# A change to a kernel

A Trainium2 kernel in Tile. Each change is traced through the code before it is run; then its result is given, and at the end why.

## The inputs

From the reference program:

~~~python
D_MODEL = 1024
BATCH = 1
SEQ = 128
DEPTH = 1
DEC_BATCH = 1
DEC_SEQ = 1024
PAST_LEN = 128
GRID_W = 64
MIX_WIDTH = D_MODEL
LRU_WIDTH = MIX_WIDTH // 2
LRU_BLOCKS = 8
LRU_BLOCK_W = LRU_WIDTH // LRU_BLOCKS
LRU_CONV_WIDTH = 4
LRU_CONV_PAD_LEFT = 2
LRU_C = 8.0
RET_WIDTH = MIX_WIDTH - LRU_WIDTH
RET_HEADS = 4
RET_HEAD_DIM = RET_WIDTH // RET_HEADS
RET_CHUNK = 128
IN_WIDTH = 2 * LRU_WIDTH + 4 * RET_WIDTH
FFN_HIDDEN = ((8 * D_MODEL // 3 + 127) // 128) * 128
FFN_CONV_WIDTH = 3
N_MOD = 6
EPS = 1e-6
kernel_name = 'hymba_rglru_retention_convffn_dit_step'
~~~

The reference program's inputs, by name, type and shape:

~~~text
x_prompt: float32 [1, 128, 1024]
x_sample: float32 [1, 1024, 1024]
state_lru_fw: float32 [1, 1, 512]
state_lru_bw: float32 [1, 1, 512]
state_ret_fw: float32 [1, 1, 4, 128, 128]
state_ret_bw: float32 [1, 1, 4, 128, 128]
c: float32 [1, 1024]
c_ctx: float32 [1024]
norm1_w: float32 [1, 1024]
w_mod: float32 [1, 1024, 6144]
b_mod: float32 [1, 6144]
w_in: float32 [1, 1024, 3072]
lru_conv_w: float32 [1, 4, 512]
lru_conv_b: float32 [1, 512]
lru_wa_fw: float32 [1, 8, 64, 64]
lru_ba_fw: float32 [1, 512]
lru_wx_fw: float32 [1, 8, 64, 64]
lru_bx_fw: float32 [1, 512]
lru_lambda_fw: float32 [1, 512]
lru_wa_bw: float32 [1, 8, 64, 64]
lru_ba_bw: float32 [1, 512]
lru_wx_bw: float32 [1, 8, 64, 64]
lru_bx_bw: float32 [1, 512]
lru_lambda_bw: float32 [1, 512]
ret_decay_fw: float32 [1, 4]
ret_decay_bw: float32 [1, 4]
ret_gn_w: float32 [1, 512]
w_out: float32 [1, 1024, 1024]
norm2_w: float32 [1, 1024]
ffn_w_gate: float32 [1, 1024, 2816]
ffn_w_up: float32 [1, 1024, 2816]
ffn_conv_w: float32 [1, 3, 3, 2816]
ffn_conv_b: float32 [1, 2816]
ffn_w_down: float32 [1, 2816, 1024]
final_norm_w: float32 [1024]
~~~

## The kernel

This version passes the check below. Parts that the changes do not touch are left out, as marked.

~~~python
import numpy as np
import concourse.bass as bass
import concourse.tile as tile
from concourse import mybir
F32 = mybir.dt.float32
F32R = mybir.dt.float32r
BF16 = mybir.dt.bfloat16
AF = mybir.ActivationFunctionType
ALU = mybir.AluOpType
MUL, ADD, SUB = ALU.mult, ALU.add, ALU.subtract
D = 1024
T = 1152
NB = 3
BW = 384
NT = 9
KD = 8
LW = 512
FH = 2816
NF = 22
EPS = 1e-6
U = T
HW = U + 16
EV, A0, AD, ND2 = 150, 4, 8, 4
P_N1, P_N2, P_CW, P_CB, P_GB, P_LAM, P_H0, P_GN = 0, 8, 16, 32, 36, 52, 385, 68
P_BM, P_FW, P_FB, P_NE, P_DL, P_C, P_BG = 72, 104, 302, 324, 352, 353, 369
NP = 393
SEQ = ('c1 m0 p0 x0 h0 m1 x1 h1 m2 x2 w1 c0 m3 x3 m4 x4 w2 m5 x5 l0 m6 x6 w3 p1 m7 x7 | '
       'y0 s0 t1 y1 s1 t2 l1 y2 s2 t3 y3 s3 t4 y4 s4 t5 y5 s5 t6 y6 s6 t7 y7 s7 t8 t0')
WARM, NU, CD = 4, 14, 1
PIN0 = True
PIN1 = False
PINH = True
PINS = False
G0 = 0
ND = (0, 6)
CPIN = ()
M0 = 9
FB = (6, 0, 1)
EXTRA = ((4, 'l', 0), (20, 'g', 0))
PA, PB = (), ()
PINL = True
PRE = (10, 300, 100)
PM = [(m, k) for m in (1, 2, 3) for k in range(0, 8, 2)]
TORD = (1, 2, 3, 0, 4, 5, 6, 7, 8)
ORDER = ("R0 L0 R0 L0 R0 L0 R0 R0 R1 L1 L0 R1 R0 L1 L1 R1 R1 R1 R1 L2 "
         "R2 L1 R2 L2 R2 R3 L2 R2 R2 R2 R3 L3 R3 R3 L3 R3 L3 R3 L2 L3")
FIRST = (0, 12, 16, 8)
class Rot:
    def __init__(self, views):
        self.v, self.i = views, -1
    def __call__(self):
        self.i += 1
        return self.v[self.i % len(self.v)]
def body(tc, I, O):
    nc = tc.nc
    V, S, G, PE, Q = nc.vector, nc.scalar, nc.gpsimd, nc.tensor, nc.sync
    from contextlib import ExitStack
    ctx = ExitStack()
    with ctx:
        cp_ = ctx.enter_context(tc.tile_pool(name="cst", bufs=1))
        wp = ctx.enter_context(tc.tile_pool(name="wp", bufs=1))
        hp = ctx.enter_context(tc.tile_pool(name="hp", bufs=16))
        pp = ctx.enter_context(tc.tile_pool(name="pp", bufs=1, space=bass.MemoryType.PSUM))
        dp = ctx.enter_context(tc.tile_pool(name="dp", bufs=1, space=bass.MemoryType.DRAM))
        ps = pp.tile([128, 8, 512], F32, name="ps")
        ysc = dp.tile([NT, KD, 128, 128], F32, name="ysc")
        x2sc = dp.tile([NT, 128, D], F32, name="x2sc")
        rvec = dp.tile([2, 4, 128], F32, name="rvec")
        tvec = dp.tile([4, 256], F32, name="tvec")
        mrow = dp.tile([2, 2, D], F32, name="mrow")
        hsc = dp.tile([6, 128, D], F32, name="hsc")
        asc = dp.tile([NF, 128, T], F32, name="asc")
        def new(n):
            uid[0] += 1
            return cp_.tile([128, n], F32, name="c%d" % uid[0])
        uid = [0]
        ident, par = new(128), new(NP)
        Ac2, Bc2 = new(16), new(16)
        stat, mh = new(32), new(8)
        nlru, b1c, gcol = new(8), new(16), new(16)
        def wr():
            return wp.tile([128, 1024], F32, name="wr", tag="wr", bufs=4)
        def wh():
            return wp.tile([128, 1024], F32R, name="wh", tag="wh", bufs=3)
        def wl():
            return wp.tile([128, 1024], F32R, name="wl", tag="wl", bufs=3)
        def wg():
            return wp.tile([128, 1024], F32, name="wg", tag="g", bufs=2)
        def wt():
            return wp.tile([128, 1024], F32, name="wt", tag="wt", bufs=2)
        def ht_(n=U, dt=F32R, name="h", h0=0):
            return hp.tile([128, HW], dt, name=name, tag="h")[:, h0:h0 + n]
        pj = tc.tile_pool(name="pj", bufs=1)
        pq = pj.__enter__()
        def u_(name, n=U, dt=F32):
            return pq.tile([128, n], dt, name=name, tag="u", bufs=NU)
        def t_(name, n, bufs):
            return pq.tile([128, n], F32, name=name, tag=name, bufs=bufs)
        Ac1, Bc1, rcol, ecol, negsp, halfsp, mc = (
            t_(n, w, 1) for n, w in (("Ac1", 16), ("Bc1", 16), ("rcol", 28), ("ecol", 28), ("negsp", 8), ("halfsp", 8), ("mc", 64)))
        def pc(o, n=1):
            return par[:, o:o + n]
        hh = [ht_(U + 2, name="hh", h0=HW - U - 2) for _ in range(KD)]
        hl = [ht_(U + 2, name="hl", h0=HW - U - 2) for _ in range(KD)]
        def b3(v):
            return v.rearrange("p (b n) -> p b n", b=NB)
        def psg(b0):
            return ps[:, b0:b0 + NB, 0:BW]
        gb = Rot([0, 3])
        sbk = Rot([6, 7])
        def mm(out, l, r, start, stop):
            PE.matmul(out, l, r, start=start, stop=stop, skip_group_check=True)
        after, last_load = None, [None]
        def prep(src, n=1024, new=None):
            with tc.high_priority(offset=PREP):
                raw, h, l = (a()[:, :n] for a in new or (wr, wh, wl))
                with tc.issue_after(after) if after else ExitStack():
                    last_load[0] = Q.dma_start(raw, src)
                S.activation(h, raw, AF.Copy)
                G.tensor_tensor(l, raw, h.bitcast(F32), SUB)
            return h, l
        def cols(b, shift):
            return slice(b * BW, (b + 1) * BW) if not shift else slice(0 if b == 0 else 2 + b * BW, 2 + (b + 1) * BW)
        def gemm_T(b0, w, xh, xl, shift=False):
            h, l = (a.rearrange("p (k m) -> p k m", m=128) for a in w)
            nk = len(xh)
            for k in range(nk):
                for i, (a, x) in enumerate(((h, xh), (h, xl), (l, xh))):
                    for b in range(NB):
                        o = slice(2 if shift and b else 0, BW + 2 if shift else BW)
                        mm(ps[:, b0 + b, o], a[:, k, :], x[k][:, cols(b, shift)],
                           k == 0 and i == 0, k == nk - 1 and i == 2)
        def mj():
            return pq.tile([128, D], BF16, name="mj")
        def order():
            return tc.issue_after(after) if after else ExitStack()
        def crow_load(c):
            with order():
                ld = Q.dma_start(crow[c], I["crow"][:, c * D:(c + 1) * D].to_broadcast([128, D]))
            S.activation(crow[c], crow[c], AF.Silu)
            return ld
        xs, xb, msc, msh = {}, {}, {}, {}
        def x_load(k):
            xs[k] = u_("xs")[:, BW:]
            with order():
                return Q.dma_start(xs[k], I["xt"][k, :, BW:])
        def y_load(k):
            xb[k] = t_(*YT[k])
            with order():
                return Q.dma_start(xb[k], I["xt"][k, :, :BW])
        def mod_load(k):
            msc[k] = wg() if k % 2 else wr()
            with order():
                return Q.dma_start(msc[k], I["wm"][0, k])
        def shift_load(k):
            msh[k] = wr()
            with order():
                return Q.dma_start(msh[k], I["wms"][k])
        def tok_load(t):
            raw = wg()
            with order():
                ld = Q.dma_start(raw, I["x"][t * 128:(t + 1) * 128])
            S.activation(raw, raw, AF.Square, accum_out=stat[:, t:t + 1])
            return ld
        def par_load(i):
            with order():
                return Q.dma_start(ident, I["ident"]) if i else Q.dma_start(par, I["par"])
        YT = [(n, BW, c) for n, c in (("kb", 2), ("qf", 1), ("qb", 1), ("am", 1), ("kb", 2), ("qf", 1), ("qb", 1), ("am", 1))]
# ... lines 169 to 178 left out
        PREP = 0
        wf, wf0, wx = [], [], []
        def wf_load(p, v=slice(0, D)):
            if v.start == 0:
                wf0.append(u_("wraw")[:, :D])
            with order():
                return Q.dma_start(wf0[p][:, v], I["wfirst"][p, :, v])
        def half_load(i):
            return wf_load(0, slice(i * 512, (i + 1) * 512))
        def wf_prep(k):
            p, v = k // 2, slice(k % 2 * 512, (k % 2 + 1) * 512)
            if k % 2 == 0:
                wf.append((wh(), wl()) if p < 3 else (u_("wf", D, F32R), u_("wf", D, F32R)))
            h, l = (a[:, v] for a in wf[p])
            S.activation(h, wf0[p][:, v], AF.Copy)
            tc.keep_in_program_order(V.tensor_tensor(l, wf0[p][:, v], h.bitcast(F32), SUB))
        def wl_load(i):
            raw = wr()
            wx.append(raw)
            with order():
                return Q.dma_start(raw, I["win"][EXTRA[i][0]])
        def wx_prep(i):
            h, l = u_("wf", D, F32R), u_("wf", D, F32R)
            wf.append((h, l))
            S.activation(h, wx[i], AF.Copy)
            tc.keep_in_program_order(V.tensor_tensor(l, wx[i], h.bitcast(F32), SUB))
        def loads(seq):
            nonlocal after
            for a in seq.split():
                ld = {"w": wf_load, "m": mod_load, "s": shift_load, "x": x_load, "y": y_load, "c": crow_load,
                      "p": par_load, "l": wl_load, "h": half_load, "t": tok_load}[a[0]](int(a[1])) or last_load[0]
                after = ld.ins
# ... lines 211 to 236 left out
        def cond(v, k):
            return v.rearrange("p (c k) -> p c k", c=2)[:, :, k]
# ... lines 239 to 252 left out
        SS = u_("ss")
        def scale(k, c, pin=False):
            mod_dot(Ac1, k, msc[k], crow, mj(), pin, cs=(c,), pool=(0,) if k in PA else ())
            a = Ac1[:, 8 * c + k:8 * c + k + 1]
            S.activation(a, a, AF.Identity, bias=nb[:, k:k + 1], scale=pc(P_N1 + k))
        def shift(k):
            mod_dot(Bc1, k, msh[k], crow, mj(), pool=(0,) if k in PB else ())
            sh, bm = cond(Bc1, k), pc(P_BM + 8 + k)
            S.activation(hh[k][:, 0:2], sh, AF.Identity, bias=bm)
            V.scalar_tensor_tensor(hl[k][:, 0:2], sh, bm, hh[k][:, 0:2].bitcast(F32), ADD, SUB)
        def modulate(k, c, src, lo, hi, pin=False):
            sc = Ac1[:, 8 * c + k:8 * c + k + 1]
            h = hh[k][:, 2 + lo:2 + hi]
            S.activation(h, src, AF.Copy, scale=sc)
            i = V.scalar_tensor_tensor(hl[k][:, 2 + lo:2 + hi], src, sc, h.bitcast(F32), MUL, SUB)
            if pin:
                tc.keep_in_program_order(i)
        def norm(blks, b):
            n = len(blks)
            t0, nt = 3 * blks[0], 3 * n
            ss, rs = stat[:, t0:t0 + nt], stat[:, 16 + t0:16 + t0 + nt]
            V.tensor_scalar(ss, ss, 1.0 / D, EPS, MUL, ADD)
            G.tensor_tensor(rs, ss, mh[:, 0:1].to_broadcast([128, nt]), ALU.pow)
            r = SS[:, t0 * 128:(t0 + nt) * 128]
            V.tensor_tensor(r.rearrange("p (t i) -> p t i", i=128), ident[:, None, :].to_broadcast([128, nt, 128]),
                            rs[:, :, None].to_broadcast([128, nt, 128]), MUL)
            for i, blk in enumerate(blks):
                mm(ps[:, b + i, 0:BW], ones, SS[:, blk * BW:(blk + 1) * BW], True, True)
            S.activation(r.rearrange("p (b n) -> p b n", b=n), ps[:, b:b + n, 0:BW], AF.Copy)
        def m_const(i, kind, c, src):
            d = mc[:, 2 * i:2 * i + 2]
            S.activation(d, src, AF.Copy, scale=128.0 ** -0.5 if kind == "k" else 1.0)
            if kind != "x":
                return [d]
            e = mc[:, 48 + 2 * c:50 + 2 * c]
            V.tensor_scalar(e, d, pc(P_CW + 8 + c), pc(P_CB + c), MUL, ADD)
            return [e, d]
        def m_func(kind, c):
            f = {"l": AF.Gelu_apprx_tanh, "g": AF.Silu}.get(kind, AF.Identity)
            sc = 128.0 ** -0.5 if kind == "k" else 1.0
            return ((f, pc(P_CW + 8 + c)), (f, 1.0)) if kind == "x" else ((f, sc),)
        def m_finish(kind, c, dst, cs, pin=False):
            for e, (d, (f, sc)) in enumerate(zip(dst, m_func(kind, c))):
                for n, v in enumerate((slice(0, 128), slice(128, T))):
                    i = S.activation(d[:, v], dst[-1][:, v], f, bias=cs[e][:, n:n + 1], scale=sc)
                    if pin:
                        tc.keep_in_program_order(i)
        def w_first(j, k):
            if j >= 4:
                return [v[:, k * 128:(k + 1) * 128] for v in wf[j]]
            return [v.rearrange("p (k j m) -> p k j m", k=2, j=4)[:, k % 2, j] for v in wf[k // 2]]
        def part(k, js, blks, bank, by_tile):
            prod = [(j, i, w, x) for j in js for i, (w, x) in enumerate(zip((0, 0, 1), (hh, hl, hh)))]
            prod = [p + (blk,) for p in (prod if by_tile else sorted(prod, key=lambda q: q[1])) for blk in blks]
            for j, i, w, x, blk in sorted(prod, key=lambda q: (q[1], q[4])) if k == 0 and len(blks) == 2 else prod:
                mm(ps[:, bank(j, blk), 2 if blk else 0:BW + 2], w_first(j, k)[w], x[k][:, cols(blk, True)],
                   k == 0 and i == 0, k == KD - 1 and i == 2)
        def sample(k):
            for lo, hi in ((BW, 2 * BW), (2 * BW, T)) if k == 0 else ((BW, T),):
                modulate(k, 1, xs[k][:, lo - BW:hi - BW], lo, hi, PINH)
        def block0(k):
            modulate(k, 0, xb[k][:, 0:128], 0, 128)
            modulate(k, 1, xb[k][:, 128:], 128, BW)
            shift(k)
# ... lines 317 to 334 left out
        FK = tuple(zip(FIRST, "xkvq", (0,) * 4)) + EXTRA
        def raw_out(i, b):
            S.activation(early[i][-1][:, BW:].rearrange("p (b n) -> p b n", b=2), ps[:, b:b + 2, 2:BW + 2], AF.Copy)
# ... lines 338 to 397 left out
        def mod_bg(m, k, dst, rows, junk, raw, pin=False):
            with tc.issue_after(after) if after and m < 4 else ExitStack():
                Q.dma_start(raw, I["wm"][m, k])
            mod_dot(dst, k, raw, rows, junk, pin, pool=(0,) if (m, k) in PM else ())
        def mod_gate(g, grow):
            for c in range(2):
                v = gcol[:, 8 * c:8 * c + 8]
                V.tensor_tensor(v, v, pc(P_BG + 8 * g, 8), ADD)
            b = 3 if g else sbk()
            PE.transpose(ps[0:16, b, 0:128], gcol, ident)
            S.activation(grow[0:16, 0:128], ps[0:16, b, 0:128], AF.Copy)
            Q.dma_start(mrow[g].rearrange("c (k n) -> (c k) n", n=128), grow[0:16, 0:128])
        todo = [(m, k) for m in (1, 2, 3) for k in range(KD)]
# ... lines 411 to 420 left out
        def lru(c):
# ... lines 422 to 432 left out
            gw = [a.rearrange("p (g m) -> p g m", m=128) for a in wgt]
            def gate(i, dst):
                g = gb()
                gemm_T(g, (gw[0][:, i, :], gw[1][:, i, :]), [xh], [xl])
                S.activation(b3(dst), psg(g), AF.Sigmoid, bias=pc(P_GB + 4 * i + c))
# ... lines 438 to 473 left out
        def ret(h):
            RK, = mtile(12 + h, "k", h)
            yield
            RV, = mtile(16 + h, "v", h)
            yield
            RVN, RSB, RSF = (u_(n) for n in ("rvn", "rsb", "rsf"))
# ... lines 480 to 488 left out
            SB, SF = (v[:, 0:1024].rearrange("p (c e) -> p c e", e=128) for v in (RSB, RSF))
# ... lines 490 to 529 left out
            RQ, = mtile(8 + h, "q", h)
            yield
            RG, = mtile(20 + h, "g", h)
            yield
            for blk in range(3):
# ... lines 535 to 560 left out
                var, rstd = gsc[:, 0:3], gsc[:, 3:6]
                V.tensor_scalar(var, ag[:, :, 1], EPS, None, ADD)
                G.tensor_tensor(rstd, var, mh[:, 0:3], ALU.pow)
                for i in range(3):
                    V.tensor_scalar(tl(on, i), ps[:, bo, i * 128:(i + 1) * 128], bnag[:, 2 * i:2 * i + 1],
                                    rstd[:, i:i + 1], SUB, MUL)
                b = sbk()
                for i in range(3):
                    PE.transpose(ps[:, b, i * 128:(i + 1) * 128], tl(on, i), ident)
                sl = slice(blk * BW, (blk + 1) * BW)
                V.scalar_tensor_tensor(RG[:, sl], ps[:, b, 0:BW], pc(P_GN + h), RG[:, sl], MUL, MUL)
                Q.dma_start(ysc[3 * blk:3 * blk + 3, 2 * h + 1].rearrange("t p i -> p t i"),
                            RG[:, sl].rearrange("p (t i) -> p t i", i=128))
            yield
        gens = {"LR"[i] + str(c): f(c) for c in range(4) for i, f in enumerate((lru, ret))}
        for i, g in enumerate(ORDER.split()):
            PREP = PRE[1] if i >= PRE[0] else PRE[2]
            next(gens[g])
            if i >= M0:
                mod_step()
        assert not todo
        Q.dma_start(O["nlru"], nlru)
        mod_gate(0, t_("so", 128, 1))
        g1 = [wg(), wg()]
        pj.__exit__(None, None, None)
        fpc = tc.tile_pool(name="fp", bufs=1)
        fp = fpc.__enter__()
        xb0 = [fp.tile([128, KD, BW], F32R, name="xb%d" % i) for i in range(2)]
        xq = {q: [fp.tile([128, 4, BW], F32R, name="x%s%d" % (q, i)) for i in range(2)] for q in ("11", "21", "22")}
        woh = [ht_(D, name="woh") for _ in range(KD)]
        wol = [ht_(D, name="wol") for _ in range(KD)]
        Y = {}
        def y_load(t, part):
            if part == 0:
                Y[t] = (wh(), wl())
            y, (h, l) = wr(), Y[t]
            sl = slice(0, 768) if part == 0 else slice(768, 1024)
            ks = slice(0, 6) if part == 0 else slice(6, 8)
            Q.dma_start(y[:, sl].rearrange("p (k i) -> p k i", i=128), ysc[t, ks].rearrange("k p i -> p k i"))
            S.activation(h[:, sl], y[:, sl], AF.Copy)
            V.tensor_tensor(l[:, sl], y[:, sl], h[:, sl].bitcast(F32), SUB)
        def wo_prep(k):
            raw = wr()
            Q.dma_start(raw, I["wout"][k])
            S.activation(woh[k], raw, AF.Copy)
            G.tensor_tensor(wol[k], raw, woh[k].bitcast(F32), SUB)
        def nat(pair, xh, xl, w_h, w_l, first, last, hs=(0, 1)):
            for h in hs:
                for i, (a, w) in enumerate(((xh, w_h), (xh, w_l), (xl, w_h))):
                    mm(ps[:, pair + h, :], a, w[:, h * 512:(h + 1) * 512], first and i == 0, last and i == 2)
        def y_mm(t, k, pair):
            h, l = Y[t]
            sl = slice(k * 128, (k + 1) * 128)
            nat(pair, h[:, sl], l[:, sl], woh[k], wol[k], k == 0, k == KD - 1)
        def x_row(t):
            xv = wr()
            Q.dma_start(xv, I["x"][t * 128:(t + 1) * 128])
            return xv
        def post(t, pair):
            xv = x_row(t)
            tm = wt()
            c = 0 if t == 0 else 1
            V.tensor_tensor(tm.rearrange("p (h n) -> p h n", h=2), ps[:, pair:pair + 2, :],
                            g1[c].rearrange("p (h n) -> p h n", h=2), MUL)
            V.tensor_tensor(xv, xv, tm, ADD)
            Q.dma_start(x2sc[t], xv)
            ss, rs = stat[:, t:t + 1], stat[:, 16 + t:17 + t]
            S.activation(tm, xv, AF.Square, accum_out=ss)
            V.tensor_scalar(ss, ss, 1.0 / D, EPS, MUL, ADD)
            G.tensor_tensor(rs, ss, mh[:, 0:1], ALU.pow)
            V.tensor_scalar(tm, xv, rs, None, MUL)
            ht = fp.tile([128, KD, 128], F32, name="ht", tag="ht")
            for q in range(2):
                b = sbk()
                for i in range(4):
                    k = 4 * q + i
                    PE.transpose(ps[:, b, i * 128:(i + 1) * 128], tm[:, k * 128:(k + 1) * 128], ident)
                for i in range(4):
                    k = 4 * q + i
                    S.activation(ht[:, k], ps[:, b, i * 128:(i + 1) * 128], AF.Identity,
                                 bias=Bc2[:, 8 * c + k:8 * c + k + 1], scale=Ac2[:, 8 * c + k:8 * c + k + 1])
            sl = slice(t % 3 * 128, (t % 3 + 1) * 128)
            parts = {0: ((xb0, ht),), 1: ((xq["11"], ht[:, 0:4]), (xq["21"], ht[:, 4:8])), 2: ((xq["22"], ht[:, 4:8]),)}
            for (xh, xl), src in parts[t // 3]:
                V.tensor_copy(xh[:, :, sl], src)
                V.tensor_tensor(xl[:, :, sl], src, xh[:, :, sl].bitcast(F32), SUB)
            if 3 <= t < 8:
                Q.dma_start(hsc[t - 3].rearrange("p (k i) -> p k i", i=128), ht)
            return ht
        pr = Rot([0, 2, 4, 0, 2, 4, 2, 4, 0])
        for c in range(2):
            Q.dma_start(g1[c], mrow[0, c:c + 1].to_broadcast([128, D]))
        pairs = {}
        for t in range(3):
            pairs[t] = pr()
            y_load(t, 0)
        for k in range(6):
            wo_prep(k)
            for t in range(3):
                y_mm(t, k, pairs[t])
        wo_prep(6)
        wo_prep(7)
        for t in range(3):
            y_load(t, 1)
            for k in (6, 7):
                y_mm(t, k, pairs[t])
            post(t, pairs[t])
        WO = (3, 6, 4, 7, 5, 8)
        y_load(WO[0], 0)
        for j, t in enumerate(WO[:-1]):
            p_ = pr()
            y_load(WO[j + 1], 0)
            y_load(t, 1)
            for k in range(KD):
                y_mm(t, k, p_)
            post(t, p_)
        p_ = pr()
        y_load(8, 1)
        gr, ga = [], [fp.tile([128, U], F32, name="ga")]
        pu, p1_ = fp.tile([128, 4 * BW], F32, name="pu"), Rot([0, 3])
        bw = lambda v, j: v[:, j * BW:(j + 1) * BW]
        X = {q: [[v[:, k] for k in range(4)] for v in xq[q]] for q in xq}
        X0 = [[v[:, k] for k in range(KD)] for v in xb0]
        psf = ps.rearrange("p b n -> p (b n)")
        cvp = psf[:, 0:U]
        reg = Rot([ps[:, b, 0:BW] for b in range(3, 8)])
        rs3 = lambda v: v[:, 128:].rearrange("p (r c) -> p r c", c=64)
        class Pinned:
            def __init__(self, e):
                self.e = e
            def __getattr__(self, op):
                f = getattr(self.e, op)
                return lambda *a, **k: tc.keep_in_program_order(f(*a, **k))
        v_, s_, g_, pe_ = (Pinned(e) for e in (V, S, G, PE))
        v3 = lambda v: v.rearrange("p (k m) -> p k m", m=128)
        def sw():
            return (wp.tile([128, 1024], F32R, name="sh", tag="g", bufs=2),
                    wp.tile([128, 1024], F32R, name="sl", tag="wt", bufs=2))
        class Mat:
            def __init__(self, p, m, raws=None):
                self.p, self.m, self.raw, self.w = p, m, [], {}
                for r in raws or (None, None):
                    self.load(r)
            def load(self, r=None):
                self.raw.append(wr() if r is None else r)
                Q.dma_start(self.raw[-1], I["wffn"][2 * self.p + len(self.raw) - 1, self.m])
            @property
            def d(self):
                return gr[2 * self.m:2 * self.m + 2]
            def split(self, name, raw):
# ... lines 711 to 714 left out
                for (o, i) in raw:
                    s_.activation(h[:, o], i, AF.Copy)
                for (o, i) in raw:
                    g_.tensor_tensor(l[:, o], i, h[:, o].bitcast(F32), SUB)
                f = [v3(v) for v in (h, l)]
                a, b = ([v[:, 4 * j:4 * j + 4] for v in f] for j in range(2))
                self.w.update({"n1": dict(n1=f, a11=a, a12=b), "n2": dict(n2=f, a22=b), "s12": dict(s1=a, s2=b),
                               "s43": dict(s4=a, s3=b)}[name])
            def n1(self):
                self.split("n1", [(slice(0, 1024), self.raw[0])])
            def n2(self):
                self.split("n2", [(slice(0, 1024), self.raw[1])])
            def sums(self, j):
                a11, a12, a21, a22 = (r[:, i * 512:(i + 1) * 512] for r in self.raw for i in range(2))
                if j == 0:
                    self.s = fp.tile([128, D], F32, name="s12", tag="ht")
                s1, s2 = self.s[:, :512], self.s[:, 512:]
                for o, x, y, op in (((s1, a21, a22, ADD), (s2, s1, a11, SUB)), ((a11, a11, a21, SUB), (a12, a12, s2, SUB)))[j]:
                    g_.tensor_tensor(o, x, y, op)
            def sums_in_place(self):
                a11, a12, a21, a22 = (r[:, i * 512:(i + 1) * 512] for r in self.raw for i in range(2))
                for o, x, y, op in ((a22, a21, a22, ADD), (a21, a11, a21, SUB), (a11, a22, a11, SUB), (a12, a12, a11, SUB)):
                    g_.tensor_tensor(o, x, y, op)
                self.s = None
            def s12(self):
                a, b = self.raw
                self.split("s12", [(slice(0, 1024), self.s)] if self.s is not None else
                           [(slice(0, 512), b[:, 512:]), (slice(512, 1024), a[:, :512])])
            def s43(self):
                a, b = self.raw
                self.split("s43", [(slice(0, 512), a[:, 512:]),
                                   (slice(512, 1024), a[:, :512] if self.s is not None else b[:, :512])])
            def prod(self, o, w, x, first):
                w = self.w[w]
                nk = len(x[0])
                for k in range(nk):
                    for i, (a, b) in enumerate(((0, 0), (0, 1), (1, 0))):
                        pe_.matmul(o, w[a][:, k, :], x[b][k], start=first and k == 0 and i == 0,
                                   stop=k == nk - 1 and i == 2, skip_group_check=True)
            def b0(self, j):
                o = reg()
                self.prod(o, "n%d" % (j + 1), X0, True)
                s_.activation(bw(self.d[j], 0), o, AF.Copy)
            def p1(self):
                self.A = reg()
                self.prod(self.A, "a11", X["11"], True)
                self.f = tmp(p1_())
                s_.activation(self.f, self.A, AF.Copy)
            def p2(self):
                self.prod(self.A, "a12", X["21"], False)
                s_.activation(bw(self.d[0], 1), self.A, AF.Copy)
            def p6(self):
                self.B = reg()
                self.prod(self.B, "s2", X["t2"], True)
                self.u = tmp(1)
                v_.tensor_tensor(self.u, self.f, self.B, ADD)
            def p5(self):
                self.C = reg()
                self.prod(self.C, "s1", X["t1"], True)
            def r5(self):
                self.v = tmp(2)
                v_.tensor_tensor(self.v, self.f, self.C, ADD)
            def p7(self):
                self.prod(self.B, "s3", X["t3"], False)
                v_.tensor_tensor(bw(self.d[1], 2), self.v, self.B, ADD)
            def p3(self):
                self.prod(self.C, "s4", X["22"], False)
                v_.tensor_tensor(bw(self.d[0], 2), self.u, self.C, ADD)
            def p4(self):
                self.prod(self.B, "a22", X["t4"], False)
                v_.tensor_tensor(bw(self.d[1], 1), self.f, self.B, ADD)
        def tmp(i):
            return bw(pu, i)
        class Conv:
            def __init__(self, n):
                self.n, self.g, self.u, self.o = n, gr[n % 2], gr[2 + n % 2], ga[n % 2]
                self.j = iter([(j, c) for j in range(9) if j != 4 for c in range(1 + (j // 3 == 1))])
            def center(self):
                n = self.n
                s_.activation(cvp, self.g, AF.Identity, bias=pc(P_FB + n), scale=pc(P_FW + 9 * n + 4))
            def taps(self, n):
                gs, cs, g = rs3(self.g), rs3(cvp), self.g
                for j, c in [next(self.j) for _ in range(n)]:
                    dr, dc = j // 3 - 1, j % 3 - 1
                    wt_ = pc(P_FW + 9 * self.n + j)
                    if c:
                        o = cvp[:, max(0, -dc):128 - max(0, dc)]
                        v_.scalar_tensor_tensor(o, g[:, max(0, dc):128 - max(0, -dc)], wt_, o, MUL, ADD)
                        continue
                    rl, rh, cl, ch = max(0, -dr), 16 - max(0, dr), max(0, -dc), 64 - max(0, dc)
                    o = cs[:, rl:rh, cl:ch]
                    v_.scalar_tensor_tensor(o, gs[:, rl + dr:rh + dr, cl + dc:ch + dc], wt_, o, MUL, ADD)
            def gelu(self):
                s_.activation(self.o, cvp, AF.Gelu_apprx_tanh)
            def gated(self):
                v_.tensor_tensor(self.o, self.o, self.u, MUL)
                Q.dma_start(asc[self.n], self.o)
        dw = []
        def w_down(e=g_):
            raw = wr()
            h, l = (wh(), wl()) if len(dw) % 5 < 3 else sw()
            Q.dma_start(raw, I["wdown"][len(dw) % NF])
            s_.activation(h, raw, AF.Copy)
            e.tensor_tensor(l, raw, h.bitcast(F32), SUB)
            dw.append((h, l))
        def a_prep(i):
            a = at()
            raw, h, l = (bw(a, j) for j in range(3))
            Q.dma_start(raw.bitcast(F32), asc[i % NF][:, i // NF * BW:(i // NF + 1) * BW])
            s_.activation(h, raw.bitcast(F32), AF.Copy)
            v_.tensor_tensor(l, raw.bitcast(F32), h.bitcast(F32), SUB)
            ah.append((h, l))
        ah = []
        class Down:
            n1 = n2 = staticmethod(w_down)
            def s43(self):
                for i in range(A0):
                    a_prep(i)
                w_down()
            def __getattr__(self, a):
                return lambda *x: None
        def matrix(M, nx, cA, cB, m):
            if m:
                cA.center()
            else:
                cA.gated()
                cB.taps(5)
            nx.n1()
            nx.sums(0)
            M.b0(0)
            if m:
                cA.taps(5)
            M.p1()
            if not m:
                cB.gelu()
            M.p6()
            if m:
                cA.taps(5)
            else:
                cB.gated()
            M.p5()
            M.r5()
            nx.s12()
            if m:
                cA.gelu()
            M.p2()
            if m:
                cB.center()
            nx.n2()
            nx.sums(1)
            M.p7()
            if m:
                cB.taps(4)
            M.b0(1)
            M.p3()
            if m:
                cB.taps(1)
            nx.s43()
            M.p4()
        Ma = Mat(0, 0)
        Ma.n1()
        Ma.n2()
        Mb = Mat(0, 1, [wr()])
        for k in range(KD):
            y_mm(8, k, p_)
        gr += [ht_(dt=F32, name="gr") for _ in range(3)]
        t123 = [[ht_(name="t") for _ in range(2)] for _ in range(4)]
        t4 = [ht_(name="t") for _ in range(3)]
        gr.insert(0, ht_(dt=F32, name="gr"))
        ga.append(ht_(dt=F32, name="ga"))
        def xt(T, hl):
            return [bw(t123[k][hl], T - 1) if T < 4 else bw(t4[hl], k) if k < 3 else bw(t4[2], hl) for k in range(4)]
        X.update({"t%d" % T: [xt(T, hl) for hl in range(2)] for T in range(1, 5)})
        def t_sum(i, a, b):
            a, b = (v.rearrange("p (k i) -> p k i", i=128) for v in (a, b))
            tt = [v[:, BW:].rearrange("p (k q i) -> p k q i", q=3, i=128) for v in gr[2:4]]
            r4 = gr[1][:, BW:BW + 512].rearrange("p (k i) -> p k i", i=128)
            for j, t in enumerate(tt):
                f, g = slice(2 * j, 2 * j + 2), slice(4 + 2 * j, 6 + 2 * j)
                V.tensor_tensor(t[:, :, 0], b[:, f], a[:, f], SUB)
                V.tensor_tensor(t[:, :, 1], b[:, g], t[:, :, 0], SUB)
                V.tensor_tensor(t[:, :, 2], b[:, g], b[:, f], SUB)
                V.tensor_tensor(r4[:, f], a[:, g], t[:, :, 1], SUB)
            return i, tt, r4
        def t_split(i, tt, r4):
            sl = slice(i * 128, (i + 1) * 128)
            for k in range(4):
                src = tt[k // 2][:, k % 2]
                h, l = (v.rearrange("p (q n) -> p q n", n=BW)[:, :, sl] for v in t123[k])
                S.activation(h, src, AF.Copy)
                V.tensor_tensor(l, src, h.bitcast(F32), SUB)
            for v, ks in ((t4[0:2], slice(0, 3)), ((t4[2], t4[2][:, BW:]), slice(3, 4))):
                h, l = (a[:, :(ks.stop - ks.start) * BW].rearrange("p (k n) -> p k n", n=BW)[:, :, sl] for a in v)
                S.activation(h, r4[:, ks], AF.Copy)
                V.tensor_tensor(l, r4[:, ks], h.bitcast(F32), SUB)
        def h_load(t, v):
            with tc.high_priority(offset=300):
                Q.dma_start(v, hsc[t - 3])
            return v
        Ma.b0(0)
        Ma.b0(1)
        t0 = t_sum(0, h_load(3, ga[0][:, :D]), h_load(6, pu[:, BW:BW + D]))
        Mb.n1()
        Mb.load(ga[0][:, :D])
        ht8 = post(8, p_).rearrange("p k i -> p (k i)")
        h4, h7, h5 = h_load(4, wg()), h_load(7, wg()), h_load(5, ga[1][:, :D])
        Ma.p1()
        Ma.p2()
        Ma.sums_in_place()
        Mb.n2()
        Mb.b0(0)
        Mb.b0(1)
        Mb.b0 = lambda j: None
        t_split(*t0)
        t_split(*t_sum(1, h4, h7))
        t_split(*t_sum(2, h5, ht8))
        Ma.s12()
        Ma.s43()
        Ma.p6()
        Ma.p5()
        Ma.r5()
        Ma.p7()
        Mb.sums(0)
        Mb.s12()
        Mb.sums(1)
        Ma.p3()
        Mb.s43()
        Ma.p4()
        at = Rot([v for k in t123 for v in k] + t4)
        for p in range(NF // 2):
            cA, cB = Conv(2 * p), Conv(2 * p + 1)
            Ma = Mat(p + 1, 0) if p + 1 < NF // 2 else Down()
            matrix(Mb, Ma, cA, cB, 1)
            if p + 1 < NF // 2:
                Mb = Mat(p + 1, 1)
                matrix(Ma, Mb, cA, cB, 0)
        fpc.__exit__(None, None, None)
        p2 = ctx.enter_context(tc.tile_pool(name="p2", bufs=1))
        n_ = lambda name, bufs=1, dt=F32: p2.tile([128, D], dt, name=name, tag=name, bufs=bufs)
        hv = lambda v: v.rearrange("p (h n) -> p h n", n=512)
        crow = g2 = fnw = None
        def out_tile(t, pair):
            halves = 2 if t == NT - 1 else 1
            ss, rs = stat[:, t:t + 1], stat[:, 16 + t:17 + t]
            part = stat[:, 30:32]
            xv = n_("xv", 3)
            Q.dma_start(xv, x2sc[t])
            dst = O["yp"] if t == 0 else O["ys"][(t - 1) * 128:t * 128]
            tm, sq = n_("tm", 3), n_("sq")
            w = D // halves
            for h in range(halves):
                sl = slice(h * w, (h + 1) * w)
                with tc.high_priority(offset=EV):
                    V.tensor_tensor(hv(tm[:, sl]), ps[:, pair + h * (halves - 1):pair + h + 3 - halves, :],
                                    hv(g2[0 if t == 0 else 1][:, sl]), MUL)
                    V.tensor_tensor(tm[:, sl], tm[:, sl], xv[:, sl], ADD)
                S.activation(sq[:, sl], tm[:, sl], AF.Square, scale=1.0 / 32,
                             accum_out=ss if halves == 1 else part[:, h:h + 1])
            if halves > 1:
                V.scalar_tensor_tensor(ss, part[:, 0:1], EPS, part[:, 1:2], ADD, ADD)
            else:
                V.tensor_scalar(ss, ss, EPS, None, ADD)
            G.tensor_tensor(rs, ss, mh[:, 0:1], ALU.pow)
            for h in range(halves):
                sl = slice(h * w, (h + 1) * w)
                V.scalar_tensor_tensor(tm[:, sl], tm[:, sl], rs, fnw[:, sl], MUL, MUL)
                Q.dma_start(dst[:, sl], tm[:, sl])
        mw = []
        for i in range(A0, AD):
            a_prep(i)
        w_down()
        cA.gated()
        cB.taps(5)
        pairs = ((6, 4, 0), (2, 6, 4), (0, 2, 6))
        def d_mm(g, n, i, hs=(0, 1)):
            h, l = (v[:, i * 128:(i + 1) * 128] for v in ah[g * NF + n])
            nat(pairs[g][i], h, l, *dw[g * NF + n], n == 0, n == NF - 1, hs)
        for g in range(3):
            for n in range(NF):
                j = g * NF + n
                if j + AD < 3 * NF:
                    a_prep(j + AD)
                if j not in (1, 2) and len(dw) < 3 * NF:
                    w_down(v_)
                for i in range(2 if j < 3 else 0 if j >= 3 * NF - ND2 else 3):
                    d_mm(g, n, i)
                if j == 3 * NF - 1:
                    for i, hs in ((0, (0, 1)), (1, (0, 1)), (2, (0,)), (2, (1,))):
                        for m in range(NF - ND2, NF):
                            d_mm(g, m, i, hs)
                        if hs[-1]:
                            out_tile(3 * g + i, pairs[g][i])
                if j == 2:
                    cB.gelu()
                    cB.gated()
                    for m in range(3):
                        d_mm(g, m, 2)
                        if m < 2:
                            w_down(v_)
                if j == 3:
                    crow = [n_("crow", 2) for c in range(2)]
                    for c in range(2):
                        crow_load(c)
                if 4 <= j < 12:
                    mw.append(n_("mw", 3))
                    Q.dma_start(mw[-1], I["wm"][4, j - 4])
                if 6 <= j < 14:
                    mod_dot(gcol, j - 6, mw[j - 6], crow, n_("mj2", 1, BF16), True)
                if j == 16:
                    mod_gate(1, n_("sq"))
                    g2 = [n_("g2", 2), n_("g2", 2)]
                    for c in range(2):
                        Q.dma_start(g2[c], mrow[1, c:c + 1].to_broadcast([128, D]))
                    fnw = n_("fnw")
                    Q.dma_start(fnw, I["fnw"].to_broadcast([128, D]))
            for i in range(3 if g < 2 else 0):
                out_tile(3 * g + i, pairs[g][i])
_OUTS = {"yp": (128, D), "ys": (1024, D), "nlru": (128, 8), "nret_fw": (4, 128, 128), "nret_bw": (4, 128, 128)}
def _pack(inputs):
    f = {k: np.asarray(v, dtype=np.asarray(v).dtype) for k, v in inputs.items()}
    col = lambda a, n: np.asarray(a).reshape(n, 128).T
    d = {}
    d["x"] = np.concatenate([f["x_prompt"][0], f["x_sample"][0]], 0)
    d["xt"] = d["x"].T.reshape(8, 128, T)
    par = np.zeros((128, NP), np.float32)
    def put(o, a):
        par[:, o:o + a.shape[1]] = a
# ... lines 1042 to 1044 left out
    put(P_CB, col(f["lru_conv_b"][0], 4))
    for i, n in enumerate(("lru_ba_fw", "lru_bx_fw", "lru_ba_bw", "lru_bx_bw")):
        put(P_GB + 4 * i, col(f[n][0], 4))
    for i, s in enumerate(("fw", "bw")):
        put(P_LAM + 4 * i, col(f["lru_lambda_" + s][0], 4))
        put(P_H0 + 4 * i, col(f["state_lru_" + s][0, 0], 4))
    put(P_LAM + 8, np.repeat(np.concatenate([f["ret_decay_fw"], f["ret_decay_bw"]], 1), 128, axis=0))
    put(P_GN, col(f["ret_gn_w"][0], 4))
    bm = f["b_mod"][0].reshape(6, D)
    for i, m in enumerate((1, 0, 3, 4)):
        put(P_BM + 8 * i, col(bm[m], 8))
    put(P_FW, f["ffn_conv_w"][0].reshape(9, NF, 128).transpose(2, 1, 0).reshape(128, 9 * NF))
    put(P_FB, col(f["ffn_conv_b"][0], NF))
    p = np.arange(128, dtype=np.float32)
    ne = np.stack([p + 1, 127 - p, 0 * p + 128, p + 1, 128 - p, p, 0 * p + 128], 1)
    put(P_NE, np.repeat(ne, 4, axis=1))
    par[127, P_DL] = 1.0
    for i, m in enumerate((2, 5)):
        put(P_BG + 8 * i, col(bm[m], 8))
    put(P_C, np.stack([col(f["c_ctx"], 8), col(f["c"][0], 8)], 2).reshape(128, 16))
    d["par"] = par
    d["ident"] = np.eye(128, dtype=np.float32)
    wm = f["w_mod"][0].reshape(D, 6, 8, 128).transpose(1, 2, 3, 0)
    d["wm"] = wm[[1, 3, 4, 2, 5]]
# ... lines 1069 to 1071 left out
    d["wfirst"] = d["win"][list(FIRST)].reshape(4, 128, 4, 2, 128).transpose(2, 1, 3, 0, 4).reshape(4, 128, 1024)
    wg = np.zeros((4, 128, 4, 128), np.float32)
    for i, n in enumerate(("lru_wa_fw", "lru_wx_fw", "lru_wa_bw", "lru_wx_bw")):
        for b in range(8):
            s = 64 * (b % 2)
            wg[b // 2, s:s + 64, i, s:s + 64] = f[n][0, b]
    d["wgate"] = wg.reshape(4, 128, 512)
    d["sret"] = np.stack([f["state_ret_fw"][0, 0], f["state_ret_bw"][0, 0]])
# ... lines 1080 to 1086 left out
def kernel(**inputs):
# ... lines 1088 to 1091 left out
    I = {n: nc.dram_tensor("in_" + n, a.shape, mybir.dt.from_np(a.dtype), kind="ExternalInput").ap()
         for n, a in arrays.items()}
    O = {n: nc.dram_tensor("out_" + n, s, F32, kind="ExternalOutput").ap() for n, s in _OUTS.items()}
# ... lines 1095 to 1102 left out
~~~

## The check

Each version is built for the chip and then run in the instruction-level simulator with its race detector on. The run must end, and the outputs must be finite and agree with the reference within bounds. A version can fail by a data race, a semaphore race, a deadlock, NaN or inf, wrong values, a read of memory that it has not written, or a refusal by the build. The simulator fills memory that was never written with NaN and refuses most reads of bytes that still belong to an earlier tile. Tile gives a tile its slot at its first write; tiles of one tag take their slots in the order in which the code first writes them, while other ready work may be reordered; a deadlock over slots is found when the kernel is built.

## Change 1, to the kernel above

~~~diff
--- before.py
+++ after.py
@@ -20,7 +20,7 @@
 EPS = 1e-6
 U = T
 HW = U + 16
-EV, A0, AD, ND2 = 150, 4, 8, 4
+EV, A0, AD, ND1, ND2, FK = 150, 3, 7, 4, 4, 6
 P_N1, P_N2, P_CW, P_CB, P_GB, P_LAM, P_H0, P_GN = 0, 8, 16, 32, 36, 52, 385, 68
 P_BM, P_FW, P_FB, P_NE, P_DL, P_C, P_BG = 72, 104, 302, 324, 352, 353, 369
 NP = 393
@@ -616,37 +616,58 @@
             xv = wr()
             Q.dma_start(xv, I["x"][t * 128:(t + 1) * 128])
             return xv
+        class Pinned:
+            def __init__(self, e):
+                self.e = e
+            def __getattr__(self, op):
+                f = getattr(self.e, op)
+                return lambda *a, **k: tc.keep_in_program_order(f(*a, **k))
+        v_, s_, g_, pe_ = (Pinned(e) for e in (V, S, G, PE))
+        class Post:
+            def __init__(self, t, pair, V=V, S=S, G=G, PE=PE):
+                self.__dict__.update(t=t, pair=pair, c=0 if t == 0 else 1, V=V, S=S, G=G, PE=PE)
+                self.xv = x_row(t)
+            def gate(self):
+                t, V, xv = self.t, self.V, self.xv
+                self.tm = tm = wt()
+                V.tensor_tensor(tm.rearrange("p (h n) -> p h n", h=2), ps[:, self.pair:self.pair + 2, :],
+                                g1[self.c].rearrange("p (h n) -> p h n", h=2), MUL)
+                V.tensor_tensor(xv, xv, tm, ADD)
+                Q.dma_start(x2sc[t], xv)
+            def norm(self):
+                t, tm, V = self.t, self.tm, self.V
+                ss, rs = stat[:, t:t + 1], stat[:, 16 + t:17 + t]
+                self.S.activation(tm, self.xv, AF.Square, accum_out=ss)
+                V.tensor_scalar(ss, ss, 1.0 / D, EPS, MUL, ADD)
+                self.G.tensor_tensor(rs, ss, mh[:, 0:1], ALU.pow)
+                V.tensor_scalar(tm, self.xv, rs, None, MUL)
+            def features(self):
+                t, c, tm = self.t, self.c, self.tm
+                ht = fp.tile([128, KD, 128], F32, name="ht", tag="ht")
+                for q in range(2):
+                    b = sbk()
+                    for i in range(4):
+                        k = 4 * q + i
+                        self.PE.transpose(ps[:, b, i * 128:(i + 1) * 128], tm[:, k * 128:(k + 1) * 128], ident)
+                    for i in range(4):
+                        k = 4 * q + i
+                        self.S.activation(ht[:, k], ps[:, b, i * 128:(i + 1) * 128], AF.Identity,
+                                          bias=Bc2[:, 8 * c + k:8 * c + k + 1], scale=Ac2[:, 8 * c + k:8 * c + k + 1])
+                if 3 <= t < 8:
+                    Q.dma_start(hsc[t - 3].rearrange("p (k i) -> p k i", i=128), ht)
+                return ht
+            def halves(self, ht):
+                t, V = self.t, self.V
+                sl = slice(t % 3 * 128, (t % 3 + 1) * 128)
+                parts = {0: ((xb0, ht),), 1: ((xq["11"], ht[:, 0:4]), (xq["21"], ht[:, 4:8])), 2: ((xq["22"], ht[:, 4:8]),)}
+                for (xh, xl), src in parts[t // 3]:
+                    V.tensor_copy(xh[:, :, sl], src)
+                    V.tensor_tensor(xl[:, :, sl], src, xh[:, :, sl].bitcast(F32), SUB)
         def post(t, pair):
-            xv = x_row(t)
-            tm = wt()
-            c = 0 if t == 0 else 1
-            V.tensor_tensor(tm.rearrange("p (h n) -> p h n", h=2), ps[:, pair:pair + 2, :],
-                            g1[c].rearrange("p (h n) -> p h n", h=2), MUL)
-            V.tensor_tensor(xv, xv, tm, ADD)
-            Q.dma_start(x2sc[t], xv)
-            ss, rs = stat[:, t:t + 1], stat[:, 16 + t:17 + t]
-            S.activation(tm, xv, AF.Square, accum_out=ss)
-            V.tensor_scalar(ss, ss, 1.0 / D, EPS, MUL, ADD)
-            G.tensor_tensor(rs, ss, mh[:, 0:1], ALU.pow)
-            V.tensor_scalar(tm, xv, rs, None, MUL)
-            ht = fp.tile([128, KD, 128], F32, name="ht", tag="ht")
-            for q in range(2):
-                b = sbk()
-                for i in range(4):
-                    k = 4 * q + i
-                    PE.transpose(ps[:, b, i * 128:(i + 1) * 128], tm[:, k * 128:(k + 1) * 128], ident)
-                for i in range(4):
-                    k = 4 * q + i
-                    S.activation(ht[:, k], ps[:, b, i * 128:(i + 1) * 128], AF.Identity,
-                                 bias=Bc2[:, 8 * c + k:8 * c + k + 1], scale=Ac2[:, 8 * c + k:8 * c + k + 1])
-            sl = slice(t % 3 * 128, (t % 3 + 1) * 128)
-            parts = {0: ((xb0, ht),), 1: ((xq["11"], ht[:, 0:4]), (xq["21"], ht[:, 4:8])), 2: ((xq["22"], ht[:, 4:8]),)}
-            for (xh, xl), src in parts[t // 3]:
-                V.tensor_copy(xh[:, :, sl], src)
-                V.tensor_tensor(xl[:, :, sl], src, xh[:, :, sl].bitcast(F32), SUB)
-            if 3 <= t < 8:
-                Q.dma_start(hsc[t - 3].rearrange("p (k i) -> p k i", i=128), ht)
-            return ht
+            p = Post(t, pair)
+            p.gate()
+            p.norm()
+            p.halves(p.features())
         pr = Rot([0, 2, 4, 0, 2, 4, 2, 4, 0])
         for c in range(2):
             Q.dma_start(g1[c], mrow[0, c:c + 1].to_broadcast([128, D]))
@@ -667,15 +688,13 @@
             post(t, pairs[t])
         WO = (3, 6, 4, 7, 5, 8)
         y_load(WO[0], 0)
-        for j, t in enumerate(WO[:-1]):
+        for j, t in enumerate(WO[:-2]):
             p_ = pr()
             y_load(WO[j + 1], 0)
             y_load(t, 1)
             for k in range(KD):
                 y_mm(t, k, p_)
             post(t, p_)
-        p_ = pr()
-        y_load(8, 1)
         gr, ga = [], [fp.tile([128, U], F32, name="ga")]
         pu, p1_ = fp.tile([128, 4 * BW], F32, name="pu"), Rot([0, 3])
         bw = lambda v, j: v[:, j * BW:(j + 1) * BW]
@@ -685,13 +704,6 @@
         cvp = psf[:, 0:U]
         reg = Rot([ps[:, b, 0:BW] for b in range(3, 8)])
         rs3 = lambda v: v[:, 128:].rearrange("p (r c) -> p r c", c=64)
-        class Pinned:
-            def __init__(self, e):
-                self.e = e
-            def __getattr__(self, op):
-                f = getattr(self.e, op)
-                return lambda *a, **k: tc.keep_in_program_order(f(*a, **k))
-        v_, s_, g_, pe_ = (Pinned(e) for e in (V, S, G, PE))
         v3 = lambda v: v.rearrange("p (k m) -> p k m", m=128)
         def sw():
             return (wp.tile([128, 1024], F32R, name="sh", tag="g", bufs=2),
@@ -871,12 +883,24 @@
                 cB.taps(1)
             nx.s43()
             M.p4()
+        p_ = [pr(), pr()]
+        y_load(8, 0)
+        y_load(5, 1)
+        y_load(8, 1)
+        P5 = Post(5, p_[0], v_, s_, g_, pe_)
         Ma = Mat(0, 0)
         Ma.n1()
+        for k in range(KD):
+            y_mm(5, k, p_[0])
+        P5.gate()
         Ma.n2()
+        P5.norm()
         Mb = Mat(0, 1, [wr()])
+        P8 = Post(8, p_[1], v_, s_, g_, pe_)
         for k in range(KD):
-            y_mm(8, k, p_)
+            if k == FK:
+                P5.halves(P5.features())
+            y_mm(8, k, p_[1])
         gr += [ht_(dt=F32, name="gr") for _ in range(3)]
         t123 = [[ht_(name="t") for _ in range(2)] for _ in range(4)]
         t4 = [ht_(name="t") for _ in range(3)]
@@ -891,44 +915,52 @@
             r4 = gr[1][:, BW:BW + 512].rearrange("p (k i) -> p k i", i=128)
             for j, t in enumerate(tt):
                 f, g = slice(2 * j, 2 * j + 2), slice(4 + 2 * j, 6 + 2 * j)
-                V.tensor_tensor(t[:, :, 0], b[:, f], a[:, f], SUB)
-                V.tensor_tensor(t[:, :, 1], b[:, g], t[:, :, 0], SUB)
-                V.tensor_tensor(t[:, :, 2], b[:, g], b[:, f], SUB)
-                V.tensor_tensor(r4[:, f], a[:, g], t[:, :, 1], SUB)
-            return i, tt, r4
-        def t_split(i, tt, r4):
+                v_.tensor_tensor(t[:, :, 0], b[:, f], a[:, f], SUB)
+                v_.tensor_tensor(t[:, :, 1], b[:, g], t[:, :, 0], SUB)
+                v_.tensor_tensor(t[:, :, 2], b[:, g], b[:, f], SUB)
+                v_.tensor_tensor(r4[:, f], a[:, g], t[:, :, 1], SUB)
             sl = slice(i * 128, (i + 1) * 128)
-            for k in range(4):
-                src = tt[k // 2][:, k % 2]
-                h, l = (v.rearrange("p (q n) -> p q n", n=BW)[:, :, sl] for v in t123[k])
-                S.activation(h, src, AF.Copy)
-                V.tensor_tensor(l, src, h.bitcast(F32), SUB)
-            for v, ks in ((t4[0:2], slice(0, 3)), ((t4[2], t4[2][:, BW:]), slice(3, 4))):
-                h, l = (a[:, :(ks.stop - ks.start) * BW].rearrange("p (k n) -> p k n", n=BW)[:, :, sl] for a in v)
-                S.activation(h, r4[:, ks], AF.Copy)
-                V.tensor_tensor(l, r4[:, ks], h.bitcast(F32), SUB)
+            n_ = lambda v: v.rearrange("p (q n) -> p q n", n=BW)[:, :, sl]
+            return ([(tt[k // 2][:, k % 2], *(n_(v) for v in t123[k])) for k in range(4)],
+                    [(r4[:, :3], *(n_(v[:, :3 * BW]) for v in t4[:2])),
+                     (r4[:, 3:], *(n_(v[:, :BW]) for v in (t4[2], t4[2][:, BW:])))])
+        def t_split(sums, part, *todo):
+            for src, h, l in sums[part]:
+                if "h" in todo:
+                    s_.activation(h, src, AF.Copy)
+                if "l" in todo:
+                    v_.tensor_tensor(l, src, h.bitcast(F32), SUB)
         def h_load(t, v):
-            with tc.high_priority(offset=300):
+            with tc.high_priority(offset=600):
                 Q.dma_start(v, hsc[t - 3])
             return v
+        both = (0, 1)
+        t0 = t_sum(0, h_load(3, ga[0][:, :D]), h_load(6, pu[:, BW:BW + D]))
+        Mb.load(ga[0][:, :D])
+        h4, h5, h7 = h_load(4, wg()), h_load(5, ga[1][:, :D]), h_load(7, pu[:, BW:BW + D])
+        P8.gate()
+        t_split(t0, 0, "h", "l")
+        P8.norm()
+        Ma.sums_in_place()
+        t_split(t0, 1, "h", "l")
         Ma.b0(0)
         Ma.b0(1)
-        t0 = t_sum(0, h_load(3, ga[0][:, :D]), h_load(6, pu[:, BW:BW + D]))
+        t1 = t_sum(1, h4, h7)
+        Ma.p1()
+        ht8 = P8.features()
         Mb.n1()
-        Mb.load(ga[0][:, :D])
-        ht8 = post(8, p_).rearrange("p k i -> p (k i)")
-        h4, h7, h5 = h_load(4, wg()), h_load(7, wg()), h_load(5, ga[1][:, :D])
-        Ma.p1()
+        Ma.s12()
+        for p in both:
+            t_split(t1, p, "h", "l")
         Ma.p2()
-        Ma.sums_in_place()
+        Mb.b0(0)
         Mb.n2()
-        Mb.b0(0)
+        t2 = t_sum(2, h5, ht8.rearrange("p k i -> p (k i)"))
+        t_split(t2, 0, "h", "l")
         Mb.b0(1)
         Mb.b0 = lambda j: None
-        t_split(*t0)
-        t_split(*t_sum(1, h4, h7))
-        t_split(*t_sum(2, h5, ht8))
-        Ma.s12()
+        t_split(t2, 1, "h", "l")
+        P8.halves(ht8)
         Ma.s43()
         Ma.p6()
         Ma.p5()
@@ -980,11 +1012,12 @@
                 V.scalar_tensor_tensor(tm[:, sl], tm[:, sl], rs, fnw[:, sl], MUL, MUL)
                 Q.dma_start(dst[:, sl], tm[:, sl])
         mw = []
+        cB.taps(3)
         for i in range(A0, AD):
             a_prep(i)
+        cB.taps(2)
         w_down()
         cA.gated()
-        cB.taps(5)
         pairs = ((6, 4, 0), (2, 6, 4), (0, 2, 6))
         def d_mm(g, n, i, hs=(0, 1)):
             h, l = (v[:, i * 128:(i + 1) * 128] for v in ah[g * NF + n])
@@ -994,9 +1027,9 @@
                 j = g * NF + n
                 if j + AD < 3 * NF:
                     a_prep(j + AD)
-                if j not in (1, 2) and len(dw) < 3 * NF:
+                if not 0 < j < ND1 and len(dw) < 3 * NF:
                     w_down(v_)
-                for i in range(2 if j < 3 else 0 if j >= 3 * NF - ND2 else 3):
+                for i in range(2 if j < ND1 else 0 if j >= 3 * NF - ND2 else 3):
                     d_mm(g, n, i)
                 if j == 3 * NF - 1:
                     for i, hs in ((0, (0, 1)), (1, (0, 1)), (2, (0,)), (2, (1,))):
@@ -1004,14 +1037,14 @@
                             d_mm(g, m, i, hs)
                         if hs[-1]:
                             out_tile(3 * g + i, pairs[g][i])
-                if j == 2:
+                if j == ND1 - 1:
                     cB.gelu()
                     cB.gated()
-                    for m in range(3):
+                    for m in range(ND1):
                         d_mm(g, m, 2)
-                        if m < 2:
+                        if m < ND1 - 1:
                             w_down(v_)
-                if j == 3:
+                if j == ND1:
                     crow = [n_("crow", 2) for c in range(2)]
                     for c in range(2):
                         crow_load(c)
~~~

### Trace

1. The hunks, in order.
 - Constants: `A0, AD` go from 4, 8 to 3, 7, and `ND1 = 4` and `FK = 6` are added at module level.
 - `Pinned` moves up. `post` is cut into class `Post` (`gate`, `norm`, `features`, `halves`) over tags `wr`, `wt`, `ht`, banks `pair` and 6/7, and `x2sc`, `hsc`, `stat`.
 - The WO loop stops at `WO[:-2]`, so token 5 leaves it.
 - A new prologue has `p_ = [pr(), pr()]`, loads of Y, `P5`, `P8`, and a call under `if k == FK`.
 - `t_sum` and `t_split` become pinned and are split by part. The `h_load` priority becomes 600, h7 goes to `pu`, and the steps around the products are reordered.
 - The down phase moves `cB.taps`, and its bounds 3 become `ND1`.

2. Banks of the new pairs. `pr` yields 0, 2, 4 for t = 0..2. The loop over 3, 6, 4, 7 takes 0, 2, 4, 2. Then `p_` is [4, 0]. Token 5 uses banks 4 and 5, token 8 uses banks 0 and 1, and the transposes use 6 and 7. `reg` starts at bank 3, so `Ma.b0(0)` takes 3 and `Ma.b0(1)` takes 4, which `P5.gate` has read earlier in program order. The tracked dependency orders them. No bank clash appears.

3. Is Y loaded for token 5? In the loop, j = 3 (t = 7) runs `y_load(WO[4], 0)`, which is `y_load(5, 0)`. After it come `y_load(8, 0)`, `y_load(5, 1)` and `y_load(8, 1)`. Both tokens get parts 0 and 1, and `wh`/`wl` hold Y5 and Y8 with one slot left over. This closes on `y_load(WO[j + 1], 0)`.

4. Could the `wr` tag (4 slots) lock? The two part-1 temporaries are released after their splits. The live tiles are then x5, Ma raw 1, Ma raw 2 and Mb raw 1, which makes four. `P8 = Post(8, ...)` needs a fifth, which waits for x5. The last reader of x5 is `V.tensor_scalar(tm, self.xv, rs, None, MUL)` in `P5.norm()`, placed before `Mb = Mat(0, 1, [wr()])`. That release depends on nothing later, so there is no cycle in `wr`.

5. Tags `wt`, `g` and `ht`. P5's `tm` and P8's `tm` fill two `wt` slots at most. `h4` in `wg` takes the slot of `g1[0]`, whose last reader was token 0, and `g1[1]` is last read by `P8.gate()`. The single `ht` slot passes from ht8 to `Mb.sums(0)` after `P8.halves(ht8)`. Which tags `split` picks is in lines 711 to 714, left out; the printed lines show no cycle.

6. The names. `FK = 6` is a module constant. Is the `FK` of `if k == FK:` that one? `body` itself contains `FK = tuple(zip(FIRST, "xkvq", (0,) * 4)) + EXTRA`. It sits at the level of `with ctx:` in `body`, not in an inner function. Python therefore makes `FK` local to `body` everywhere. The `if k == FK:` stands in the same function, after that assignment, so it reads the tuple `((0,'x',0), (12,'k',0), (16,'v',0), (8,'q',0), (4,'l',0), (20,'g',0))`.

7. Running the loop by hand:
 - k = 0 compares 0 with the tuple, which is False.
 - k = 6 compares 6 with the tuple, which is False.
 - k = 7 is False as well.

 An integer compared with a tuple raises nothing. So `P5.halves(P5.features())` is never emitted. No other line calls `features` or `halves` on `P5`; the remaining calls are `P5.gate()` and `P5.norm()`.

8. What those calls would have written. For t = 5, `t // 3` is 1 and `sl` is 256:384. `halves` would write columns 256:384 of `xq["11"]` and `xq["21"]`, both the high and the low tile. `features` would write `hsc[2]`. Does anything else write them? Tokens 3 and 4 write columns 0:128 and 128:256. Token 5 left the `WO[:-2]` loop, so its `post(t, p_)` is gone. Nothing else writes `hsc[2]`, since `hsc[t - 3]` takes t = 3, 4, 6, 7 only.

9. The readers. `h_load(5, ga[1][:, :D])` does `Q.dma_start(v, hsc[t - 3])` from `hsc[2]`, a DRAM tile region never written. `Ma.p1()` runs `self.prod(self.A, "a11", X["11"], True)`, where `x[b][k]` spans all 384 columns of `xq["11"]`, 256:384 included. Those SBUF bytes lie in pool `fp`, opened after `pj.__exit__`, so they are either never-written bytes of this tile or bytes last held by a `pj` tile. `Ma.p2` does the same with `xq["21"]`. Both reads happen on every schedule.

10. Would this show up as NaN in an output instead? The DRAM load carries NaN to `ga[1]`, then `t_sum(2, h5, ...)` would spread it. That step is later in the pinned Vector order than `t_sum(1)`, while the product `Ma.p1` comes earlier. The first event is the read of unwritten or foreign bytes itself, whether from `hsc[2]` or from `xq["11"]`.

11. Remaining places. `t_sum` defines a local `n_`, which does not touch the later `n_`. In `t_sum`, `r4[:, :3]` goes with `v[:, :3 * BW]`, giving shapes [128, 3, 128], as before. `Mb.load(ga[0][:, :D])` follows the reads of h3 in `t_sum(0)`, and h7 into `pu` follows the reads of h6; both overwrites are tracked tile dependencies. In `Post`, the keyword defaults bind the plain engines for `post` and the pinned ones for P5 and P8.

12. The down phase. `at` has 8 + 3 = 11 buffers, and at j = 3, after `a_prep(10)` and before `d_mm(g, m, 2)`, entries 0 to 10 are all live, which just fills them. `cB.taps(3)` plus `cB.taps(2)` equals the former 5. With `ND1` = 4, `w_down(v_)` is skipped at j = 1, 2, 3 and made up by three calls for m = 0, 1, 2 at j = 3, each after `d_mm(g, m, 2)`. Banks 0 and 1, those of i = 2 in group 0, belong to `cvp` until `cB.gelu()` has run, and that call comes first. These counts agree.

13. Weighing. Slots, banks and tap counts hold in the printed lines. The shadowed `FK` removes token 5's feature step on every schedule, and its missing bytes are read by `Ma.p1` and by `h_load(5, ...)`. The forecast is a read of memory that was never written or still belongs to an earlier tile. NaN in the outputs is the runner-up, if the simulator lets the read through.

Verdict before the run: it reads memory that it has not written, or goes out of bounds (chance of passing: 3 in 100).

### Result

The version produced NaN or inf.

~~~text
NonfiniteError: hsc_75 has 131072 nan elements, 100%
~~~

## Trying a fix

Steps 6 to 9 found it: the tuple FK in body shadows the constant 6, so hsc[2] stays unwritten. In hsc_75, 131072 elements are 128 x 1024, one whole hsc slot read as NaN. The new constant needs its own name; renaming the older tuple could miss left-out users.

~~~diff
--- before.py
+++ after.py
@@ -21,5 +21,5 @@
 U = T
 HW = U + 16
-EV, A0, AD, ND1, ND2, FK = 150, 3, 7, 4, 4, 6
+EV, A0, AD, ND1, ND2, P5K = 150, 3, 7, 4, 4, 6
 P_N1, P_N2, P_CW, P_CB, P_GB, P_LAM, P_H0, P_GN = 0, 8, 16, 32, 36, 52, 385, 68
 P_BM, P_FW, P_FB, P_NE, P_DL, P_C, P_BG = 72, 104, 302, 324, 352, 353, 369
@@ -899,5 +899,5 @@
         P8 = Post(8, p_[1], v_, s_, g_, pe_)
         for k in range(KD):
-            if k == FK:
+            if k == P5K:
                 P5.halves(P5.features())
             y_mm(8, k, p_[1])
~~~

P5K is assigned only at module level, so at k = 6 the comparison holds and token 5 writes hsc[2] and columns 256:384 of xq 11 and 21 before their readers. The call now adds pinned transposes and one more holder of the single ht slot, released before ht8. The risk is a slot cycle through the tags picked in the left-out part of split, or a later fault hidden so far; the printed order shows neither. Chance of passing: 85 in 100.

The patched version passed the check.

The run confirms that the name clash was the fault and that no slot cycle or second fault stops the build or the simulated run; it does not cover a chip, as the patched version was not run on one. The patch cures the fault and gives up nothing of the change. The literal 6 in the comparison, or a new name for the tuple at all its uses, would mend it too.

## Why change 1 failed

The deciding rule is Python scoping, seen in the code: an assignment anywhere in `body` makes the name local there. The NaN fill is the checker's. Before the change no module constant `FK` existed, and token 5 went through the loop, where `post(t, p_)` stood under no condition. By the code a chip would be harmed as well: the load and `Ma.p1()` would take leftover bytes as token 5's features (not run).

The trace in hindsight. Steps 6 and 7 decided it, and they hold; steps 8 and 9 name the missing writes and their readers. The result bears on step 10: the event reported was NaN in the DRAM tile `hsc`, most likely at its load. Step 13 and the verdict named the right missing bytes but the wrong kind of failure: the result was NaN or inf, and the runner-up had that kind but placed the NaN in the outputs. Step 5 rested in part on the left-out lines of `split`; the patched version leaves those lines as they were and passed, so no lock over their tags arises. No second fault showed.

To carry over. When a change adds a module-level constant that is read inside a large function, search that function for any assignment to the same name, since one makes the name local and a guard on it can silently drop the only writer of a buffer. Then check that each block removed from a loop is really emitted at its new place.
